# MoE expert loop: second-block one-hot built one pair ahead, next-pair gather moved to the second expert, output accumulation moved to the first

A Trainium2 kernel in raw Bass, reviewed for correctness before it was run.

## The reference

~~~python
import math
import jax, jax.numpy as jnp
from jax import lax
import numpy as np
D_MODEL = 1024
BATCH = 1
SEQ = 256
DEPTH = 1
N_META = 16
N_HEADS = 8
HEAD_DIM = 64
ATTN_WIDTH = N_HEADS * HEAD_DIM
IDX_HEADS = 8
IDX_DIM = 64
TOPK_MAX = 256
Q_BLOCK = 64
CONV_CH = 512
CONV_WIDTH = 31
N_BUCKETS = 32
MAX_DISTANCE = 128
N_EXPERTS = 32
TOP_K_EXPERTS = 4
D_FF = 1024
SWIGLU_LIMIT = 7.0
SWIGLU_ALPHA = 1.702
EPS = 1e-6
IDX_SCALE = (IDX_DIM ** -0.5) * (IDX_HEADS ** -0.5)
COL_Q = ATTN_WIDTH
COL_K = ATTN_WIDTH
COL_V = ATTN_WIDTH
COL_IQ = IDX_HEADS * IDX_DIM
COL_IK = IDX_DIM
COL_IW = IDX_HEADS
COL_GLU = 2 * CONV_CH
COL_GATE = 2 * D_MODEL
SPLIT_POINTS = (COL_Q,
                COL_Q + COL_K,
                COL_Q + COL_K + COL_V,
                COL_Q + COL_K + COL_V + COL_IQ,
                COL_Q + COL_K + COL_V + COL_IQ + COL_IK,
                COL_Q + COL_K + COL_V + COL_IQ + COL_IK + COL_IW,
                COL_Q + COL_K + COL_V + COL_IQ + COL_IK + COL_IW + COL_GLU)
IN_COLS = COL_Q + COL_K + COL_V + COL_IQ + COL_IK + COL_IW + COL_GLU + COL_GATE
kernel_name = "hybrid_dsa_conformer_moe_block"
def rmsnorm(x, g):
    xf = x.astype(jnp.float32)
    y = xf * lax.rsqrt(jnp.mean(xf * xf, axis=-1, keepdims=True) + EPS)
    return (y * g.astype(jnp.float32)).astype(x.dtype)
def t5_bucket(n):
    max_exact = N_BUCKETS // 2
    nf = jnp.maximum(n, 1).astype(jnp.float32)
    large = max_exact + (jnp.log(nf / max_exact) / math.log(MAX_DISTANCE / max_exact)
                         * (N_BUCKETS - max_exact)).astype(jnp.int32)
    large = jnp.minimum(large, N_BUCKETS - 1)
    return jnp.where(n < max_exact, n, large)
def sparse_attention(q, k, v, iq, ik, iw, rel_bias, topk):
    B, T = q.shape[0], q.shape[1]
    nb = -(-T // Q_BLOCK)
    Tp = nb * Q_BLOCK
    def to_blocks(a):
        a = jnp.pad(a, [(0, 0), (0, Tp - T)] + [(0, 0)] * (a.ndim - 2))
        return jnp.moveaxis(a.reshape((B, nb, Q_BLOCK) + a.shape[2:]), 1, 0)
    key_pos = jnp.arange(T, dtype=jnp.int32)
    starts = jnp.arange(nb, dtype=jnp.int32) * Q_BLOCK
    gather = jax.vmap(lambda kb, ib: kb[ib])
    def block(args):
        qb, iqb, iwb, start = args
        qpos = start + jnp.arange(Q_BLOCK, dtype=jnp.int32)
        s = jnp.einsum('bqhd,bsd->bqhs', iqb, ik).astype(jnp.float32)
        score = jnp.einsum('bqh,bqhs->bqs', iwb.astype(jnp.float32), jax.nn.relu(s)) * IDX_SCALE
        causal = key_pos[None, :] <= qpos[:, None]
        score = jnp.where(causal[None], score, -jnp.inf)
        _, sel = lax.top_k(score, topk)
        k_sel = gather(k, sel)
        v_sel = gather(v, sel)
        logits = jnp.einsum('bqhd,bqkhd->bhqk', qb, k_sel).astype(jnp.float32) * (HEAD_DIM ** -0.5)
        dist = qpos[None, :, None] - sel
        bias = rel_bias[t5_bucket(jnp.maximum(dist, 0))]
        logits = logits + jnp.moveaxis(bias, 3, 1).astype(jnp.float32)
        logits = jnp.where((dist >= 0)[:, None], logits, -jnp.inf)
        p = jax.nn.softmax(logits, axis=-1).astype(v.dtype)
        return jnp.einsum('bhqk,bqkhd->bqhd', p, v_sel)
    out = lax.map(block, (to_blocks(q), to_blocks(iq), to_blocks(iw), starts))
    out = jnp.moveaxis(out, 0, 1).reshape(B, Tp, N_HEADS * HEAD_DIM)
    return out[:, :T]
def conformer_conv(u, conv_w, conv_b, ln_g, ln_b, w_conv_out):
    a, g = jnp.split(u, 2, axis=-1)
    y = a * jax.nn.sigmoid(g)
    y = lax.conv_general_dilated(y, conv_w[:, None, :].astype(y.dtype), window_strides=(1,),
                                 padding=[(CONV_WIDTH - 1, 0)],
                                 dimension_numbers=('NWC', 'WIO', 'NWC'),
                                 feature_group_count=CONV_CH) + conv_b
    yf = y.astype(jnp.float32)
    mu = jnp.mean(yf, axis=-1, keepdims=True)
    var = jnp.mean(jnp.square(yf - mu), axis=-1, keepdims=True)
    yf = (yf - mu) * lax.rsqrt(var + EPS) * ln_g.astype(jnp.float32) + ln_b.astype(jnp.float32)
    y = jax.nn.silu(yf).astype(u.dtype)
    return y @ w_conv_out
def moe_ffn(h, w_router, b_router, w_ug, b_ug, w_down, b_down):
    B, T, D = h.shape
    hf = h.reshape(B * T, D)
    logits = (hf @ w_router + b_router).astype(jnp.float32)
    vals, idx = lax.top_k(logits, TOP_K_EXPERTS)
    gates = jax.nn.softmax(vals, axis=-1)
    combine = jnp.sum(jax.nn.one_hot(idx, N_EXPERTS, dtype=jnp.float32) * gates[..., None], axis=1)
    def expert(acc, params):
        wug, bug, wd, bd, c = params
        ug = hf @ wug + bug
        gate = jnp.minimum(ug[:, :D_FF], SWIGLU_LIMIT)
        up = jnp.clip(ug[:, D_FF:], -SWIGLU_LIMIT, SWIGLU_LIMIT)
        act = (up + 1.0) * gate * jax.nn.sigmoid(SWIGLU_ALPHA * gate)
        y = act @ wd + bd
        return acc + c[:, None].astype(y.dtype) * y, None
    acc, _ = lax.scan(expert, jnp.zeros_like(hf), (w_ug, b_ug, w_down, b_down, combine.T))
    return acc.reshape(B, T, D)
def setup_inputs(seed: int = 0) -> dict:
    key = jax.random.key(seed)
    ks = jax.random.split(key, 24)
    f32 = jnp.float32
    nrm = lambda k, shape, s: jax.random.normal(k, shape, f32) * s
    return {
        "x": nrm(ks[0], (BATCH, SEQ, D_MODEL), 1.0),
        "meta_tokens": nrm(ks[1], (N_META, D_MODEL), 1.0),
        "rel_bias": nrm(ks[2], (N_BUCKETS, N_HEADS), 0.5),
        "norm_mix": 1.0 + nrm(ks[3], (DEPTH, D_MODEL), 0.02),
        "w_in": nrm(ks[4], (DEPTH, D_MODEL, IN_COLS), D_MODEL ** -0.5),
        "b_gate": nrm(ks[5], (DEPTH, 2 * D_MODEL), 0.1),
        "w_attn_out": nrm(ks[6], (DEPTH, ATTN_WIDTH, D_MODEL), ATTN_WIDTH ** -0.5),
        "conv_w": nrm(ks[7], (DEPTH, CONV_WIDTH, CONV_CH), CONV_WIDTH ** -0.5),
        "conv_b": nrm(ks[8], (DEPTH, CONV_CH), 0.01),
        "conv_ln_g": 1.0 + nrm(ks[9], (DEPTH, CONV_CH), 0.02),
        "conv_ln_b": nrm(ks[10], (DEPTH, CONV_CH), 0.01),
        "w_conv_out": nrm(ks[11], (DEPTH, CONV_CH, D_MODEL), CONV_CH ** -0.5),
        "w_out": nrm(ks[12], (DEPTH, D_MODEL, D_MODEL), D_MODEL ** -0.5),
        "norm_ffn": 1.0 + nrm(ks[13], (DEPTH, D_MODEL), 0.02),
        "w_router": nrm(ks[14], (DEPTH, D_MODEL, N_EXPERTS), D_MODEL ** -0.5),
        "b_router": nrm(ks[15], (DEPTH, N_EXPERTS), 0.01),
        "w_up_gate": nrm(ks[16], (DEPTH, N_EXPERTS, D_MODEL, 2 * D_FF), D_MODEL ** -0.5),
        "b_up_gate": nrm(ks[17], (DEPTH, N_EXPERTS, 2 * D_FF), 0.01),
        "w_down": nrm(ks[18], (DEPTH, N_EXPERTS, D_FF, D_MODEL), D_FF ** -0.5),
        "b_down": nrm(ks[19], (DEPTH, N_EXPERTS, D_MODEL), 0.01),
        "norm_final": 1.0 + nrm(ks[20], (D_MODEL,), 0.02),
    }
def reference(x, meta_tokens, rel_bias, norm_mix, w_in, b_gate, w_attn_out, conv_w, conv_b,
              conv_ln_g, conv_ln_b, w_conv_out, w_out, norm_ffn, w_router, b_router,
              w_up_gate, b_up_gate, w_down, b_down, norm_final):
    B, S, D = x.shape
    topk = min(TOPK_MAX, S // 4)
    meta = jnp.broadcast_to(meta_tokens[None].astype(x.dtype), (B, N_META, D))
    h = jnp.concatenate([meta, x], axis=1)
    T = h.shape[1]
    for l in range(DEPTH):
        hn = rmsnorm(h, norm_mix[l])
        proj = hn @ w_in[l]
        q, k, v, iq, ik, iw, glu_in, gate_in = jnp.split(proj, SPLIT_POINTS, axis=-1)
        q = q.reshape(B, T, N_HEADS, HEAD_DIM)
        k = k.reshape(B, T, N_HEADS, HEAD_DIM)
        v = v.reshape(B, T, N_HEADS, HEAD_DIM)
        iq = iq.reshape(B, T, IDX_HEADS, IDX_DIM)
        y_a = sparse_attention(q, k, v, iq, ik, iw, rel_bias, topk) @ w_attn_out[l]
        y_b = conformer_conv(glu_in, conv_w[l], conv_b[l], conv_ln_g[l], conv_ln_b[l], w_conv_out[l])
        g_a, g_b = jnp.split(jax.nn.sigmoid(gate_in + b_gate[l]), 2, axis=-1)
        h = h + (g_a * y_a + g_b * y_b) @ w_out[l]
        h = h + moe_ffn(rmsnorm(h, norm_ffn[l]), w_router[l], b_router[l], w_up_gate[l],
                        b_up_gate[l], w_down[l], b_down[l])
    return rmsnorm(h, norm_final)[:, N_META:]
_drawn_inputs = setup_inputs
def setup_inputs(seed=0):
    import zlib
    import numpy as np
    out = dict(_drawn_inputs(seed))
    spreads = {}
    factors = {'conv_b': 4.287,
     'conv_ln_g': 3.755,
     'conv_ln_b': 8.0,
     'b_router': 3.087,
     'b_up_gate': 8.0,
     'b_down': 8.0,
     'norm_final': 2.952}
    for name, (base, spread) in spreads.items():
        noise = np.random.default_rng([zlib.crc32(name.encode()), seed]).standard_normal(out[name].shape)
        drawn = base * np.exp(spread * noise) if base else spread * noise
        out[name] = __import__('jax').numpy.asarray(drawn.astype(out[name].dtype))
    for name, factor in factors.items():
        out[name] = (out[name] * factor).astype(out[name].dtype)
    return out
~~~

## The kernel before

This version passed the check below.

Parts that the change does not touch are left out, as marked.

~~~python
from contextlib import ExitStack
import numpy as np
import concourse.bass as bass
from concourse import mybir
F32 = mybir.dt.float32
I32 = mybir.dt.int32
U32 = mybir.dt.uint32
ALU = mybir.AluOpType
ACT = mybir.ActivationFunctionType
AX_X = mybir.AxisListType.X
P = 128
META = 16
D = 1024
KD = D // P
SEQ = 256
QT = SEQ // P
T = META + SEQ
HEADS = 8
DH = 64
HP = HEADS // 2
TOPK = 64
IDX_SCALE = (64 ** -0.5) * (8 ** -0.5)
CH = 512
CT = CH // P
TAPS = 31
NB = 32
E = 32
FF = 1024
CAP = 64
PASS_CAP = 2 * CAP
PASSES = SEQ // PASS_CAP
PAIRS = E // 2
EPS = 1e-6
FAR = -1.0e30
TAKEN = -3.0e38
NTOE = 2 * T - 1
C_Q, C_K, C_V, C_IQ, C_IK, C_IW, C_GLU, C_GATE = 0, 512, 1024, 1536, 2048, 2112, 2120, 3144
UNIT_COLS = 256
SLOT = 2048
KEY0 = [0, META, META + P]
KEYN = [META, P, P]
SEEN = [META + P, T]
FRONT = [("in", C_GLU + CH), ("in", C_GLU), ("in", C_GLU + CH + UNIT_COLS), ("in", C_GLU + UNIT_COLS),
# ... lines 44 to 48 left out
NF = len(FRONT)
UP_UNITS, DOWN_UNITS = KD, FF // P
PAIR_UNITS = 2 * UP_UNITS + DOWN_UNITS
BODY_UNITS = 2 * PAIR_UNITS
RING = 12
assert BODY_UNITS % RING == 0
TURNS = BODY_UNITS // RING
V_MIX, V_FFN, V_CB, V_LG, V_LB, V_BG = 0, 8, 16, 20, 24, 28
V_ROWS = 44
# ... lines 58 to 61 left out
def layer(nc, x, meta, rel_bias, norm_mix, w_in, b_gate, w_attn_out, conv_w, conv_b, ln_g, ln_b,
          w_conv_out, w_out, norm_ffn, w_router, b_router, w_ug, b_ug, w_down, b_down, norm_final,
          bucket_rows, order_rows, out):
    with ExitStack() as ctx:
        def sb(name, shape, dt=F32):
            return ctx.enter_context(nc.sbuf_tensor(name, shape, dt))
        def sem(name):
            return ctx.enter_context(nc.semaphore(name))
# ... lines 70 to 166 left out
        dram_toe = nc.dram_tensor("toeplitz_rows", (P, HEADS, NTOE), F32, kind="Internal").ap()
        ps = [ctx.enter_context(nc.psum_tensor(f"bank{i}", [P, 512], F32)) for i in range(8)]
# ... lines 169 to 282 left out
        NT = len(tiles)
        U_AO, U_CO, U_WO = 21, 23, 25
# ... lines 285 to 289 left out
        CONSTS = 13 + PASSES + 1
# ... lines 291 to 385 left out
        def _(act):
# ... lines 387 to 396 left out
            for i in (2, 0, 1):
                act.wait_ge(x_loaded[i] if i < QT else meta_loaded, 16)
                rows = x_nat[:, i, :] if i < QT else meta_nat[0:META, :]
                n = P if i < QT else META
# ... lines 401 to 418 left out
            def read_tile(n):
# ... lines 420 to 428 left out
                elif kind == "ik" and i == 0:
                    act.wait_ge(pool_done, CONSTS)
                    nc.scalar.copy(ik_half[0:64, 0, :], bank[0:64, 0:T]).then_inc(idx_ready, 1)
                    ins = nc.scalar.copy(iw_t[64:72, :], bank[64:72, META:T])
                elif kind == "ik":
# ... lines 434 to 436 left out
                elif kind == "k":
                    nc.scalar.copy(k_half[0:64, 2 * i, :], bank[0:64, 0:T]).then_inc(idx_ready, 1)
                    ins = nc.scalar.copy(k_half[64:128, 2 * i + 1, :], bank[64:128, 0:T])
                elif kind == "v":
# ... lines 441 to 544 left out
            for signal in (sig_ready[1], actt_ready[1], givet_ready[1], y_act, y_more_act):
                act.sem_inc(signal, 1)
            def expert(g, b, e, blocks):
                n = 4 * g + (2 * b + e)
                for q in range(blocks):
                    act.wait_ge(gate_read[q], n + (1 + q))
                    act.wait_ge(act_ready[0], n + (1 + q))
                    act.wait_ge(act_ready[1], n + 1)
# ... lines 553 to 555 left out
                    nc.scalar.copy(act_t[q][:, e].rearrange("p (h j) n -> p j h n", h=2),
                                   (gate_ps, t0_ps)[q][:, :].rearrange("p (j h n) -> p j h n", j=4, h=2)
                                   ).then_inc(actt_ready[q], 1)
                    if (q, e) == (0, 1):
                        act.wait_ge(givet_ps_ready[0], 2 * g + (b + 1))
                        nc.scalar.copy(give_t, up_ps[:, 0:SEQ]).then_inc(givet_ready[0], 1)
                if blocks == 2:
                    act.wait_ge(givet_ps_ready[1], n + 2)
                    nc.scalar.copy(give_more_t[:, e], t1_ps[:, :].rearrange("p (c t) -> p c t", c=2)
                                   ).then_inc(givet_ready[1], 1)
                else:
                    for signal in (sig_ready[1], actt_ready[1], givet_ready[1]):
                        act.wait_ge(signal, n + 1)
                        act.sem_inc(signal, 1)
            with act.Fori(0, n_bodies) as g:
# ... lines 571 to 593 left out
        def _(dve):
# ... lines 595 to 601 left out
            for signal in (meta_loaded, *x_loaded):
                dve.wait_ge(signal, 16)
            link(nc.vector.reciprocal(stat[:, 6:8], stat[:, 3:5]))
            link(nc.vector.reciprocal(stat[0:META, 8:9], stat[0:META, 5:6]))
            for i in range(3):
                n = P if i < QT else META
                rows = x_nat[:, i, :] if i < QT else meta_nat[0:META, :]
                nc.vector.tensor_scalar(x_scaled[0:n, i, :], rows, stat[0:n, 6 + i:7 + i], None,
                                        ALU.mult).then_inc(scaled_ready, 1)
# ... lines 611 to 629 left out
            for m in range(QT * HEADS):
# ... lines 631 to 635 left out
                nc.vector.scalar_tensor_tensor(
                    out=score[:, i, 0:w], in0=relu[:, m % 2, 0:w], scalar=iw[:, i, h:h + 1],
                    in1=(score if h else seen_bias)[:, i, 0:w], op0=ALU.mult,
                    op1=ALU.add).then_inc(relu_used, 1)
            dve.wait_ge(relu_used, QT * HEADS)
# ... lines 641 to 650 left out
            def convolve():
                for j in range(TAPS):
                    for c in range(CT):
                        src = glu[:, c, META + j:META + j + SEQ]
                        if j == 0:
                            ins = nc.vector.tensor_scalar(conv[:, c, :], src, cw[:, c, 0:1],
                                                          vec[:, V_CB + c:V_CB + c + 1], ALU.mult, ALU.add)
                        else:
                            ins = nc.vector.scalar_tensor_tensor(
                                out=conv[:, c, :], in0=src, scalar=cw[:, c, j:j + 1],
# ... lines 661 to 701 left out
            softmax_scale(1)
            for half in range(2):
                for k in range(KD):
                    n = NT + half * KD + k
                    dve.wait_ge(tile_ready, n + 1)
                    if half == 0:
                        dve.wait_ge(tile_act, NT - 4)
                        nc.vector.tensor_tensor(merged[:, k, :], ps[n % 4][:, 0:SEQ], gates[:, k, :],
                                                ALU.mult).then_inc(tile_dve, 1)
                    else:
                        nc.vector.tensor_tensor(gates[:, KD + k, :], ps[n % 4][:, 0:SEQ],
                                                gates[:, KD + k, :], ALU.mult).then_inc(tile_dve, 1)
# ... lines 714 to 721 left out
            for i in range(QT):
                if i == 0:
                    dve.wait_ge(h2_ps_ready, 1)
                else:
                    dve.wait_ge(unit_used, NF)
                for c in range(2):
# ... lines 728 to 769 left out
            def experts_at(n):
                return [dve.value_load(order_of[0:1, bass.ds(n + e, 1)], min_val=0, max_val=E * PASSES + 1)
                        for e in range(2)]
            def one_hot(experts, q, dst, weighted, signal):
                for i in range(QT):
                    for e in range(2):
                        nc.vector.tensor_scalar(
                            dst[:, i, e * CAP:(e + 1) * CAP], number[:, q * CAP:(q + 1) * CAP],
                            place[:, i, bass.ds(experts[e], 1)],
                            weight[:, i, bass.ds(experts[e], 1)] if weighted else None,
                            ALU.is_equal, *([ALU.mult] if weighted else [])).then_inc(signal, 1)
            def plan_pick(experts, bank):
                one_hot(experts, 0, pick[0], False, pick_ready)
                for e in range(2):
                    nc.vector.tensor_copy(choose[0:E, bank, e * CAP:(e + 1) * CAP],
                                          ident[0:E, bass.ds(experts[e] % E, 1)].broadcast_to([E, CAP])
                                          ).then_inc(pick_ready, 1)
            def copy_picked(dst, q, value):
                dve.wait_ge(gather_ready[q], value)
                for j, src in enumerate((t0_ps, t1_ps)):
                    g_ffn = vec[:, V_FFN + 4 * j:V_FFN + 4 * j + 4].unsqueeze(2).broadcast_to([P, 4, P])
                    nc.vector.tensor_tensor(dst[:, 4 * j:4 * j + 4, :],
                                            src[:, :].rearrange("p (k n) -> p k n", k=4), g_ffn,
                                            ALU.mult).then_inc(picked_ready[q], 1)
            plan_pick([0, 1], 0)
            dve.wait_ge(weight_ps_ready, 1)
            link(nc.vector.tensor_copy(rank[:, 3 * E:3 * E + 1], ps[0][0:E, SEQ:SEQ + 1]))
            per_expert = ps[5][:, QT * E:(QT + 1) * E]
            dve.wait_ge(router_loaded, 48)
            link(nc.vector.scalar_tensor_tensor(out=rank[:, 0:E], in0=ps[5][0:E, QT * E:(QT + 1) * E],
                                                scalar=float(E), in1=rank_rows[:, 0:E],
                                                op0=ALU.mult, op1=ALU.add))
            link(nc.vector.scalar_tensor_tensor(out=rank[:, 3 * E + 1:3 * E + 2], in0=rank[:, 3 * E:3 * E + 1],
                                                scalar=float(E), in1=rank_rows[:, 2 * E + 1:2 * E + 2],
                                                op0=ALU.mult, op1=ALU.add))
            link(nc.vector.tensor_scalar(rank[:, E:2 * E], rank[:, 0:E], rank[:, 3 * E + 1:3 * E + 2], None,
                                         ALU.is_gt))
            link(nc.vector.tensor_reduce(rank[:, 3 * E + 2:3 * E + 3], rank[:, E:2 * E], AX_X, ALU.add))
            nc.vector.tensor_scalar(rank[:, 2 * E:3 * E], rank_rows[:, E:2 * E], rank[:, 3 * E + 2:3 * E + 3],
                                    None, ALU.is_equal).then_inc(rank_ready, 1)
            nc.vector.tensor_copy(combine_t[:], ps[0][0:E, 0:SEQ]).then_inc(ct_ready, 1)
            link(nc.vector.tensor_reduce(counts[:, 0:1], per_expert, AX_X, ALU.max))
            link(nc.vector.tensor_scalar(counts[:, 4:5], counts[:, 0:1], float(PASS_CAP),
                                         float(PAIRS // 2), ALU.is_gt, ALU.mult))
            link(nc.vector.tensor_scalar(bodies[:], counts[:, 4:5], float(PAIRS // 2), None, ALU.add))
            copy_picked(picked[:, 0], 0, 1)
            dve.wait_ge(order_ps_ready, 1)
            for q in range(PASSES):
                link(nc.vector.tensor_scalar(two_blocks[0:1, q * E:(q + 1) * E], ps[4][0:1, E:2 * E],
                                             float(q * PASS_CAP + CAP), None, ALU.is_gt), behind=1)
                link(nc.vector.tensor_scalar(order_of[0:1, q * E + 2:(q + 1) * E], ps[4][0:1, 2:E],
                                             float(q * E), None, ALU.add), behind=1)
            link(nc.vector.memset(counts[:, 7:8], 0.0))
            nc.vector.memset(counts[:, 6:7], 0.0).then_inc(plan_ready, 1)
            for q in range(1, PASSES):
                link(nc.vector.tensor_scalar(place[:, :, q * E:(q + 1) * E], place[:, :, 0:E],
                                             -float(q * PASS_CAP), None, ALU.add), behind=1)
            for q in range(PASSES):
                link(nc.vector.tensor_copy(weight[:, :, q * E:(q + 1) * E], combine_w[:]), behind=1)
            link(nc.vector.memset(counts[:, 7:8], 0.0))
            dve.wait_ge(plan_ready, 1)
            for signal, n in ((pick2_ready, 1), (give2_ready, 1), (picked_ready[1], 1), (gate_read[1], 1),
                              (clipped[0], 2), (clipped[1], 2), (act_ready[0], 1), (act_ready[1], 1),
                              (y_dve, 1), (y_more_dve, 1)):
                dve.sem_inc(signal, n)
            n_bodies = dve.value_load(bodies[0:1, 0:1], min_val=PAIRS // 2,
                                      max_val=PASSES * PAIRS // 2)
            dve.wait_ge(give_zeroed, 4)
            def count_on(signal, before, n):
                dve.wait_ge(signal, before)
                dve.sem_inc(signal, n)
            def expert(g, b, e, blocks, which):
                if blocks == 2:
                    for i in range(QT):
                        for c in range(2):
                            at = c * P + c * CAP
                            expert_at = bass.ds(which, 1)
                            nc.vector.tensor_scalar(
                                give_more[e][:, i, at:at + CAP], number[:, CAP:2 * CAP],
                                place[:, i, expert_at], weight[:, i, expert_at],
                                ALU.is_equal, ALU.mult).then_inc(give2_ready, 1)
                n = 4 * g + (2 * b + e)
                for q in range(blocks):
                    dve.wait_ge(unit_used, g * BODY_UNITS + (NF + b * PAIR_UNITS + (e + 1) * UP_UNITS))
                    gate, lin = ((gate_ps, up_ps), (t0_ps, t1_ps))[q]
                    nc.vector.tensor_scalar(glu_steps[:, 0, :], gate[:, :], 7.0, None,
                                            ALU.min).then_inc(gate_read[q], 1)
                    dve.wait_ge(act_ready[0], n + (1 + q))
                    dve.wait_ge(act_ready[1], n + 1)
# ... lines 859 to 861 left out
                    nc.vector.scalar_tensor_tensor(
                        out=glu_steps[:, 2, :], in0=glu_steps[:, 2, :], scalar=1.0, in1=glu_steps[:, 0, :],
                        op0=ALU.add, op1=ALU.mult).then_inc(clipped[q], 1)
                    dve.wait_ge(clipped[q], 2 * n + 4)
                    dve.wait_ge(sig_ready[q], n + (1 + q))
                    nc.vector.tensor_tensor(glu_steps[:, 3, :], glu_steps[:, 2, :], glu_steps[:, 1, :],
                                            ALU.mult).then_inc(act_ready[q], 1)
                if blocks == 1:
                    count_on(give2_ready, 4 * n + 1, 4)
                    count_on(gate_read[1], n + 1, 1)
                    count_on(clipped[1], 2 * n + 2, 2)
                    count_on(act_ready[1], n + 1, 1)
            with dve.Fori(0, n_bodies) as g:
                for b in range(2):
                    two = [dve.value_load(two_blocks[0:1, bass.ds(4 * g + (2 * b + e), 1)], min_val=0, max_val=1)
                           for e in range(2)]
                    now, then = experts_at(4 * g + 2 * b), experts_at(4 * g + (2 * b + 2))
                    with dve.If(two[0] + two[1] > 0):
                        one_hot(now, 1, pick[1], False, pick2_ready)
                        copy_picked(picked2, 1, 2 * g + (b + 2))
                    with dve.Else():
                        count_on(pick2_ready, 8 * g + (4 * b + 1), 4)
                        count_on(picked_ready[1], 4 * g + (2 * b + 1), 2)
                    one_hot(now, 0, give, True, pick_ready)
                    plan_pick(then, 1 - b)
                    for e in range(2):
                        with dve.If(two[e] > 0):
                            expert(g, b, e, 2, now[e])
                        with dve.Else():
                            expert(g, b, e, 1, now[e])
                        if e == 0:
                            copy_picked(picked[:, 1 - b], 0, 2 * g + (b + 2))
                    dve.wait_ge(unit_used, g * BODY_UNITS + (NF + (b + 1) * PAIR_UNITS))
                    nc.vector.tensor_copy(y_pair[:, 512:1024], t1_ps[:, :]).then_inc(y_dve, 1)
                    with dve.If(two[1] > 0):
                        nc.vector.tensor_copy(y_more[:, 1, :], up_ps[:, :]).then_inc(y_more_dve, 1)
                    with dve.Else():
                        count_on(y_more_dve, 2 * g + (b + 1), 1)
            dve.wait_ge(combined, 1)
            for i in range(QT):
                for c in range(2):
                    part = h2[:, i, c * 512:(c + 1) * 512]
                    nc.vector.tensor_tensor(part, acc[2 * i + c][:, :], part, ALU.add).then_inc(sum_ready, 1)
            dve.wait_ge(fin_root, 1)
            nc.vector.reciprocal(stat[:, 6:8], stat[:, 8:10]).then_inc(sum_ready, 1)
            dve.wait_ge(sum_ready, 5)
            dve.wait_ge(gfin_loaded, 16)
            for i in range(QT):
                nc.vector.scalar_tensor_tensor(out=x_nat[:, i, :], in0=h2[:, i, :], scalar=stat[:, 6 + i:7 + i],
                                               in1=gfin, op0=ALU.mult, op1=ALU.mult).then_inc(fin_ready, 1)
        @block.tensor
        def _(pe):
# ... lines 914 to 936 left out
            def project(n):
                kind, i, u, c = tiles[n]
                if n >= 4:
                    pe.wait_ge(*read_by(n - 4))
                bank = ps[n % 4]
                if kind == "v":
                    ws = [front_unit(u + j, UNIT_COLS) for j in range(2)]
                    for j, w in enumerate(ws):
                        for k in range(KD):
                            ins = mm(bank[0:KEYN[i], j * UNIT_COLS:(j + 1) * UNIT_COLS],
                                     hn[:, k, KEY0[i]:KEY0[i] + KEYN[i]], w[:, k, :],
                                     start=(k == 0), stop=(k == KD - 1))
                elif kind == "ik":
                    w = front_unit(u, C_GLU - C_IK)
                    rows = slice(0, 72) if i == 0 else slice(64, 128)
                    cols = slice(0, 72) if i == 0 else slice(0, 64)
                    for k in range(KD):
                        ins = mm(bank[rows, 0:T], w[:, k, cols], hn[:, k, :], start=(k == 0), stop=(k == KD - 1))
                else:
                    w = front_unit(u, UNIT_COLS)
                    t0 = 0 if kind in ("g", "a", "k") else META
                    for k in range(KD):
                        ins = mm(bank[:, 0:T - t0], w[:, k, c:c + P], hn[:, k, t0:T],
                                 start=(k == 0), stop=(k == KD - 1))
                ins.then_inc(tile_ready, 1)
                nxt = tiles[n + 1][2] if n + 1 < NT else U_AO
                if nxt != u:
                    pe.wait_ge(tile_ready, n + 1)
# ... lines 965 to 1017 left out
            def attend(i):
                r0 = 0 if i == 0 else 5
                pe.wait_ge(prob_ready, i + 1)
                pe.wait_ge(logit_ready, QT * HEADS)
                r = r0
                for s in range(2 + i):
                    for half in range(2):
                        if r >= 4:
                            pe.wait_ge(attn_copied, r - 3)
                        for j in range(4):
                            ins = nc.tensor.transpose(
                                ps[4 + r % 4][0:KEYN[s], j * P:(j + 1) * P],
                                probs[i][:, 4 * half + j, KEY0[s]:KEY0[s] + KEYN[s]], ident[:])
                        ins.then_inc(attn_ps_ready, 1)
                        r += 1
                pe.wait_ge(attn_copied, r)
                bank = ps[4 + r % 4]
                for h in range(HEADS):
                    for s in range(2 + i):
                        ins = mm(bank[(h % 2) * DH:(h % 2 + 1) * DH, (h // 2) * P:(h // 2 + 1) * P],
                                 v_sb[0:KEYN[s], s, h * DH:(h + 1) * DH], probs_t[0:KEYN[s], s, h, :],
                                 start=(s == 0), stop=(s == 1 + i))
                ins.then_inc(attn_ps_ready, 1)
            attend(0)
            attend(1)
            for half, (u, src) in enumerate(((U_AO, attn), (U_CO, conv))):
                ws = [front_unit(u + j, D, 2) for j in range(2)]
                if half == 0:
                    pe.wait_ge(attn_copied, 12)
                else:
                    pe.wait_ge(conv_out_ready, 1)
                for k in range(KD):
                    n = NT + half * KD + k
                    pe.wait_ge(*read_by(n - 4))
                    for q in range(4):
                        ins = mm(ps[n % 4][:, 0:SEQ], ws[q // 2][:, q % 2, k * P:(k + 1) * P], src[:, q, :],
                                 start=(q == 0), stop=(q == 3))
                    ins.then_inc(tile_ready, 1)
                pe.wait_ge(tile_ready, NT + (half + 1) * KD)
                pe.sem_inc(unit_used, 2)
            pe.wait_ge(attn_copied, 12)
            ws = [front_unit(U_WO + j, D, 2) for j in range(KD // 2)]
            for i in range(QT):
                for k in range(KD):
                    if i == 0:
                        pe.wait_ge(merged_ready, 2 * (k + 1))
                    for c in range(2):
                        ins = mm(ps[4 + 2 * i + c][:, :], merged[:, k, i * P:(i + 1) * P],
                                 ws[k // 2][:, k % 2, c * 512:(c + 1) * 512], start=(k == 0), stop=(k == KD - 1))
                    if i == 1 and k % 2:
                        ins.then_inc(unit_used, 1)
                    elif k == KD - 1:
                        ins.then_inc(h2_ps_ready, 1)
            for i in range(QT):
# ... lines 1072 to 1074 left out
                for k in range(KD):
                    c0 = (k % 2) * SEQ + i * P
                    ins = nc.tensor.transpose(ps[k // 2][:, c0:c0 + P], h_scaled[:, i, k * P:(k + 1) * P],
                                              ident[:])
                    if i == 1 and k % 2:
                        ins.then_inc(hst_ready, 1)
            pe.wait_ge(router_loaded, 48)
# ... lines 1082 to 1087 left out
            for i in range(QT):
                o = ps[4][:, i * E:(i + 1) * E]
                mm(o, ones[0:1, :], br_sb[:], start=True, stop=False)
                if i == 0:
                    pe.wait_ge(rpart_copied, 1)
                    pe.wait_ge(fold_ready, 1)
                ins = mm(o, rpart[:, i * P:(i + 1) * P], fold[:], start=False, stop=True)
            ins.then_inc(rlog_ready, 1)
            pe.wait_ge(choice_ready, 1)
            mm(ps[5][:, 0:E], before[:], chosen[:, 0, :], start=True, stop=True)
            mm(ps[5][:, E:2 * E], ones[:], chosen[:, 0, :], start=True, stop=False)
            mm(ps[5][:, E:2 * E], before[:], chosen[:, 1, :], start=False, stop=True)
            mm(ps[5][:, 2 * E:3 * E], ones[:], chosen[:, 0, :], start=True, stop=False)
            mm(ps[5][:, 2 * E:3 * E], ones[:], chosen[:, 1, :], start=False, stop=True).then_inc(place_ps_ready, 1)
            pe.wait_ge(weight_ready, 1)
            for i in range(QT):
# ... lines 1104 to 1107 left out
            def gather(q):
                for k in range(KD):
                    for i in range(QT):
                        ins = mm((t0_ps, t1_ps)[k // 4][:, (k % 4) * P:(k % 4 + 1) * P],
                                 h_scaled[:, i, k * P:(k + 1) * P], pick[q][:, i, :],
                                 start=(i == 0), stop=(i == QT - 1))
                ins.then_inc(gather_ready[q], 1)
# ... lines 1115 to 1123 left out
            for i in range(QT):
                for c in range(2):
                    mm(acc[2 * i + c][:, :], combine_t[:, i * P:(i + 1) * P], bd_sb[:, c * 512:(c + 1) * 512],
                       start=True, stop=False, skip_group_check=True)
            for signal in (gather_ready[1], actt_ps_ready[1], givet_ps_ready[1]):
                pe.sem_inc(signal, 1)
            pe.wait_ge(plan_ready, 1)
            n_bodies = pe.value_load(bodies[0:1, 0:1], min_val=PAIRS // 2,
                                     max_val=PASSES * PAIRS // 2)
            def unit(g, b, j):
                u = NF + b * PAIR_UNITS + j
                pe.wait_ge(slot_loaded[slot_of(u)], g * (16 * TURNS) + 16 * (loads_before(u) + 1))
                return ring[:, slot_of(u), :]
            def count_on(signal, before):
                pe.wait_ge(signal, before)
                pe.sem_inc(signal, 1)
            def add_outputs(n):
                for i, c in [(i, c) for i in range(QT) for c in range(2)][slice(0, 3) if n == 3 else slice(3, 4)]:
                    ins = mm(acc[2 * i + c][:, :], give_t[:, i * P:(i + 1) * P],
                             y_pair[:, c * 512:(c + 1) * 512], start=False, stop=False, skip_group_check=True)
                return ins
            def expert(g, b, e, blocks):
                n = 4 * g + (2 * b + e)
                pe.wait_ge(clipped[0], 2 * n + 2)
                if e == 1 and blocks == 2:
                    pe.wait_ge(actt_ready[1], n + 1)
                    pe.wait_ge(givet_ready[1], n + 1)
                    pe.wait_ge(picked_ready[0], 4 * g + (2 * b + 4))
                outs = [(q, c, ((gate_ps, up_ps), (t0_ps, t1_ps))[q][c // 2], c % 2)
                        for q in range(blocks) for c in range(4)]
                for q, c, bank, half in outs[::-1]:
                    if e == 1 and (q, c) == (0, 1):
                        pe.wait_ge(actt_ready[0], n)
                    mm(bank[half * CAP:(half + 1) * CAP, :], choose[0:E, b, e * CAP:(e + 1) * CAP],
                       bu_sb[:, c * 512:(c + 1) * 512], start=True, stop=False)
                for k in range(UP_UNITS):
                    w = unit(g, b, e * UP_UNITS + k)
                    for q, c, bank, half in outs:
                        tokens = (picked[:, b], picked2)[q]
                        ins = mm(bank[half * CAP:(half + 1) * CAP, :], tokens[:, k, e * CAP:(e + 1) * CAP],
                                 w[:, c * 512:(c + 1) * 512], start=False, stop=(k == UP_UNITS - 1))
                    ins.then_inc(unit_used, 1)
                if e == 1:
                    add_outputs(3)
                def transpose_act(q):
                    pe.wait_ge(act_ready[q], n + 2)
                    for j in range(4):
                        ins = nc.tensor.transpose((gate_ps, t0_ps)[q][:, j * P:(j + 1) * P],
                                                  glu_steps[:, 3, j * P:(j + 1) * P], ident[:])
                    ins.then_inc(actt_ps_ready[q], 1)
                def transpose_give():
                    add_outputs(1)
                    for i in range(QT):
                        ins = nc.tensor.transpose(up_ps[:, i * P:(i + 1) * P], give[:, i, :], ident[:])
                    ins.then_inc(givet_ps_ready[0], 1)
                if blocks == 2:
                    transpose_act(0)
                    if e == 1:
                        transpose_give()
                    pe.wait_ge(clipped[1], 2 * n + 4)
                if e == 0:
                    pe.wait_ge(pick_ready, 20 * g + (6 + 10 * (b + 1)))
                    gather(0)
                if blocks == 1:
                    transpose_act(0)
                    if e == 1:
                        transpose_give()
                    count_on(actt_ps_ready[1], n + 1)
                    count_on(givet_ps_ready[1], n + 1)
                else:
                    if e == 0:
                        pe.wait_ge(picked_ready[0], 4 * g + (2 * b + 4))
                    transpose_act(1)
                    pe.wait_ge(give2_ready, 4 * n + 5)
                    for c in range(2):
                        for i in range(QT):
                            ins = nc.tensor.transpose(t1_ps[:, c * SEQ + i * P:c * SEQ + (i + 1) * P],
                                                      give_more[e][:, i, c * P:(c + 1) * P], ident[:])
                    ins.then_inc(givet_ps_ready[1], 1)
            def down(g, b, more):
                if more:
                    pe.wait_ge(givet_ready[0], 2 * g + (b + 1))
                for f in range(DOWN_UNITS):
                    if f % 2 == 0:
                        both = [unit(g, b, 2 * UP_UNITS + f + e).rearrange("p (f n) -> p f n", f=2)
                                for e in range(2)]
                    for c, bank in enumerate((t0_ps, t1_ps)):
                        for e in range(2):
                            ins = mm(bank[e * CAP:(e + 1) * CAP, :], act_t[0][:, e, f, :],
                                     both[e][:, f % 2, c * 512:(c + 1) * 512],
                                     start=(f == 0), stop=(f == DOWN_UNITS - 1))
                    for e in more:
                        bank = (gate_ps, up_ps)[e]
                        for c in range(2):
                            ins = mm(bank[c * CAP:(c + 1) * CAP, :], act_t[1][:, e, f, :],
                                     both[e][:, f % 2, c * 512:(c + 1) * 512],
                                     start=(f == 0), stop=(f == DOWN_UNITS - 1))
                    if f % 2:
                        ins.then_inc(unit_used, 2)
                if not more:
                    pe.wait_ge(givet_ready[0], 2 * g + (b + 1))
                for e in more:
                    pe.wait_ge((y_more_act, y_more_dve)[e], 2 * g + (b + 2))
                    for i in range(QT):
                        for c in range(2):
                            ins = mm(acc[2 * i + c][:, :], give_more_t[:, e, c, i * P:(i + 1) * P],
                                     y_more[:, e, :], start=False, stop=False, skip_group_check=True)
            with pe.Fori(0, n_bodies) as g:
                for b in range(2):
                    two = [pe.value_load(two_blocks[0:1, bass.ds(4 * g + (2 * b + e), 1)], min_val=0, max_val=1)
                           for e in range(2)]
                    for signal in (y_act, y_dve, y_more_act, y_more_dve):
                        pe.wait_ge(signal, 2 * g + (b + 1))
                    with pe.If(two[0] + two[1] > 0):
                        pe.wait_ge(pick2_ready, 8 * g + (4 * b + 5))
                        gather(1)
                        pe.wait_ge(picked_ready[1], 4 * g + (2 * b + 3))
                    with pe.Else():
                        count_on(gather_ready[1], 2 * g + (b + 1))
                    pe.wait_ge(picked_ready[0], 4 * g + (2 * b + 2))
                    for e in range(2):
                        with pe.If(two[e] > 0):
                            expert(g, b, e, 2)
                        with pe.Else():
                            expert(g, b, e, 1)
                    pe.wait_ge(actt_ready[0], 4 * g + (2 * b + 2))
                    pe.wait_ge(actt_ready[1], 4 * g + (2 * b + 3))
                    pe.wait_ge(givet_ready[1], 4 * g + (2 * b + 3))
                    pe.wait_ge(picked_ready[0], 4 * g + (2 * b + 4))
                    which = two[0] + 2 * two[1]
                    with pe.If(which < 2):
                        with pe.If(which < 1):
                            down(g, b, [])
                        with pe.Else():
                            down(g, b, [0])
# ... lines 1259 to 1266 left out
            pe.wait_ge(y_dve, 2 * n_bodies + 1)
            add_outputs(3)
            add_outputs(1).then_inc(combined, 1)
def bucket_rows():
    j = np.arange(NTOE)
# ... lines 1272 to 1296 left out
def kernel(**inputs):
# ... lines 1298 to 1303 left out
    whole = ("meta_tokens", "rel_bias", "norm_final")
    nc = bacc.Bacc("TRN2", target_bir_lowering=False, num_devices=1)
    arrays, args = {}, []
    for name in order:
        v = a[name] if name in whole else a[name][0]
        arrays["in_" + name] = v
        args.append(nc.dram_tensor("in_" + name, v.shape, F32, kind="ExternalInput").ap())
    arrays["in_bucket_rows"] = bucket_rows()
    args.append(nc.dram_tensor("in_bucket_rows", (NB + 1, NTOE), F32, kind="ExternalInput").ap())
    arrays["in_order_rows"] = order_rows()
    args.append(nc.dram_tensor("in_order_rows", (E, 2 * E + 2), F32, kind="ExternalInput").ap())
    args.append(nc.dram_tensor("out", (SEQ, D), F32, kind="ExternalOutput").ap())
# ... lines 1316 to 1319 left out
~~~

## The change

The change takes work off the start of each expert pair. The selection matrix for a pair's second token block, `pick[1]`, is now always built one pair earlier, so the tensor engine can run `gather(1)` as soon as a pair begins, and the wait for its copy moves behind the first bias matmuls. The previous pair's `add_outputs` moves into the first expert, where it fills the wait for the activation. The next pair's `gather(0)` and its copy move into the second expert.

~~~diff
--- before.py
+++ after.py
@@ -791,8 +791,9 @@
                     nc.vector.tensor_tensor(dst[:, 4 * j:4 * j + 4, :],
                                             src[:, :].rearrange("p (k n) -> p k n", k=4), g_ffn,
                                             ALU.mult).then_inc(picked_ready[q], 1)
             plan_pick([0, 1], 0)
+            one_hot([0, 1], 1, pick[1], False, pick2_ready)
             dve.wait_ge(weight_ps_ready, 1)
             link(nc.vector.tensor_copy(rank[:, 3 * E:3 * E + 1], ps[0][0:E, SEQ:SEQ + 1]))
             per_expert = ps[5][:, QT * E:(QT + 1) * E]
             dve.wait_ge(router_loaded, 48)
@@ -827,9 +828,9 @@
             for q in range(PASSES):
                 link(nc.vector.tensor_copy(weight[:, :, q * E:(q + 1) * E], combine_w[:]), behind=1)
             link(nc.vector.memset(counts[:, 7:8], 0.0))
             dve.wait_ge(plan_ready, 1)
-            for signal, n in ((pick2_ready, 1), (give2_ready, 1), (picked_ready[1], 1), (gate_read[1], 1),
+            for signal, n in ((give2_ready, 1), (picked_ready[1], 1), (gate_read[1], 1),
                               (clipped[0], 2), (clipped[1], 2), (act_ready[0], 1), (act_ready[1], 1),
                               (y_dve, 1), (y_more_dve, 1)):
                 dve.sem_inc(signal, n)
             n_bodies = dve.value_load(bodies[0:1, 0:1], min_val=PAIRS // 2,
@@ -876,21 +877,20 @@
                     two = [dve.value_load(two_blocks[0:1, bass.ds(4 * g + (2 * b + e), 1)], min_val=0, max_val=1)
                            for e in range(2)]
                     now, then = experts_at(4 * g + 2 * b), experts_at(4 * g + (2 * b + 2))
                     with dve.If(two[0] + two[1] > 0):
-                        one_hot(now, 1, pick[1], False, pick2_ready)
                         copy_picked(picked2, 1, 2 * g + (b + 2))
                     with dve.Else():
-                        count_on(pick2_ready, 8 * g + (4 * b + 1), 4)
                         count_on(picked_ready[1], 4 * g + (2 * b + 1), 2)
                     one_hot(now, 0, give, True, pick_ready)
                     plan_pick(then, 1 - b)
+                    one_hot(then, 1, pick[1], False, pick2_ready)
                     for e in range(2):
                         with dve.If(two[e] > 0):
                             expert(g, b, e, 2, now[e])
                         with dve.Else():
                             expert(g, b, e, 1, now[e])
-                        if e == 0:
+                        if e == 1:
                             copy_picked(picked[:, 1 - b], 0, 2 * g + (b + 2))
                     dve.wait_ge(unit_used, g * BODY_UNITS + (NF + (b + 1) * PAIR_UNITS))
                     nc.vector.tensor_copy(y_pair[:, 512:1024], t1_ps[:, :]).then_inc(y_dve, 1)
                     with dve.If(two[1] > 0):
@@ -1147,52 +1147,60 @@
                 pe.wait_ge(clipped[0], 2 * n + 2)
                 if e == 1 and blocks == 2:
                     pe.wait_ge(actt_ready[1], n + 1)
                     pe.wait_ge(givet_ready[1], n + 1)
-                    pe.wait_ge(picked_ready[0], 4 * g + (2 * b + 4))
                 outs = [(q, c, ((gate_ps, up_ps), (t0_ps, t1_ps))[q][c // 2], c % 2)
                         for q in range(blocks) for c in range(4)]
-                for q, c, bank, half in outs[::-1]:
+                for q, c, bank, half in (outs if e == 0 else outs[::-1]):
                     if e == 1 and (q, c) == (0, 1):
                         pe.wait_ge(actt_ready[0], n)
+                    if e == 0 and (q, c) == (1, 0):
+                        pe.wait_ge(picked_ready[1], 4 * g + (2 * b + 3))
                     mm(bank[half * CAP:(half + 1) * CAP, :], choose[0:E, b, e * CAP:(e + 1) * CAP],
                        bu_sb[:, c * 512:(c + 1) * 512], start=True, stop=False)
+                if e == 0 and blocks == 1:
+                    pe.wait_ge(picked_ready[1], 4 * g + (2 * b + 3))
                 for k in range(UP_UNITS):
                     w = unit(g, b, e * UP_UNITS + k)
                     for q, c, bank, half in outs:
                         tokens = (picked[:, b], picked2)[q]
                         ins = mm(bank[half * CAP:(half + 1) * CAP, :], tokens[:, k, e * CAP:(e + 1) * CAP],
                                  w[:, c * 512:(c + 1) * 512], start=False, stop=(k == UP_UNITS - 1))
                     ins.then_inc(unit_used, 1)
-                if e == 1:
+                if e == 0:
                     add_outputs(3)
                 def transpose_act(q):
                     pe.wait_ge(act_ready[q], n + 2)
                     for j in range(4):
                         ins = nc.tensor.transpose((gate_ps, t0_ps)[q][:, j * P:(j + 1) * P],
                                                   glu_steps[:, 3, j * P:(j + 1) * P], ident[:])
                     ins.then_inc(actt_ps_ready[q], 1)
                 def transpose_give():
-                    add_outputs(1)
                     for i in range(QT):
                         ins = nc.tensor.transpose(up_ps[:, i * P:(i + 1) * P], give[:, i, :], ident[:])
                     ins.then_inc(givet_ps_ready[0], 1)
                 if blocks == 2:
                     transpose_act(0)
-                    if e == 1:
+                    if e == 0:
+                        add_outputs(1)
+                    else:
                         transpose_give()
                     pe.wait_ge(clipped[1], 2 * n + 4)
-                if e == 0:
+                if e == 1:
+                    pe.wait_ge(actt_ready[1], n + 1)
+                    pe.wait_ge(givet_ready[1], n + 1)
                     pe.wait_ge(pick_ready, 20 * g + (6 + 10 * (b + 1)))
                     gather(0)
                 if blocks == 1:
                     transpose_act(0)
-                    if e == 1:
+                    if e == 0:
+                        add_outputs(1)
+                    else:
                         transpose_give()
                     count_on(actt_ps_ready[1], n + 1)
                     count_on(givet_ps_ready[1], n + 1)
                 else:
-                    if e == 0:
+                    if e == 1:
                         pe.wait_ge(picked_ready[0], 4 * g + (2 * b + 4))
                     transpose_act(1)
                     pe.wait_ge(give2_ready, 4 * n + 5)
                     for c in range(2):
@@ -1234,11 +1242,10 @@
                            for e in range(2)]
                     for signal in (y_act, y_dve, y_more_act, y_more_dve):
                         pe.wait_ge(signal, 2 * g + (b + 1))
                     with pe.If(two[0] + two[1] > 0):
-                        pe.wait_ge(pick2_ready, 8 * g + (4 * b + 5))
+                        pe.wait_ge(pick2_ready, 8 * g + (4 * b + 4))
                         gather(1)
-                        pe.wait_ge(picked_ready[1], 4 * g + (2 * b + 3))
                     with pe.Else():
                         count_on(gather_ready[1], 2 * g + (b + 1))
                     pe.wait_ge(picked_ready[0], 4 * g + (2 * b + 2))
                     for e in range(2):
~~~

## The check

The check is the build for the chip, then a run in the instruction-level simulator with its race detector on. The run must end, and the outputs must be finite and agree with the reference within bounds. The ways it can end:

A. it passes
B. a data race: two accesses to the same memory (SBUF, PSUM or DRAM) that nothing orders, a PSUM bank conflict among them
C. a semaphore race: a wait that different increments can meet, or an increment or clear that is not ordered with a wait and can change what the wait sees
D. deadlock or hang: instructions wait on each other for ever, whether the build finds the cycle, the simulator stops, or the run times out
E. NaN or inf turns up in an output or on the way
F. wrong values: finite, but they differ from the reference by more than the check allows
G. a read of memory that was never written or still holds another tile's data, or an access out of bounds
H. the build refuses the kernel: no space, an operand or instruction that the hardware rules do not allow, or a check of the builder such as low-precision accumulation
I. the chip stops the program with an error

## The review, before the run

**`pick2_ready` counts.** The prologue `one_hot` adds 4 and each trip adds 4 more. The `sem_inc` of 1 and the `count_on` are both gone. Trip (g,b) needs the picks written one trip earlier, which is 4 + 4(2g+b) = `8 * g + (4 * b + 4)`. This gives 4, 8, 12 and matches.

**`pick[1]` reuse.** DVE rewrites it after the If.
- If the pair has a second block, `copy_picked(picked2, 1, 2g+b+2)` has already waited for `gather(1)` to finish.
- If not, `gather(1)` did not run in this trip, and an earlier trip's read was waited for then.
- DVE's own overwrites are separated by its waits on `plan_ready` and `clipped`.
- Experts [0, 1] in the prologue match those of the first `plan_pick`. `then` indexes `place` exactly as `plan_pick(then, …)` already did, including on the last trip.

**t0/t1 on the first trip.** `pick2_ready` ≥ 4 is now met before the prologue `copy_picked` reads t0/t1, and `picked_ready[0]` is waited for only after `gather(1)`. PE has already waited for `plan_ready`, whose memset follows that copy on DVE, so this is closed. On later trips, `picked_ready[0]` before `down` and `y_act`/`y_dve` at the top of the trip cover it.

**`picked_ready[1]`.** It starts at 1 and gains 2 per trip in either branch, so 4g+2b+3 is right. Both forms of expert 0 wait for it. With two blocks the wait comes at (1,0), before any write to t0/t1; the forward order touches only gate/up before that. With one block it comes before the k loop, so a two-block expert 1 is covered too.

**gate/up at expert 0.** Earlier readers are closed by `clipped[0]` ≥ 2n+2, `actt_ready[0]` before `down`, `givet_ready[0]` inside `down`, and the `y_more` waits.

**`gather(0)` in expert 1.** `actt_ready[1]` and `givet_ready[1]` ≥ n+1 show that ACT has read expert 0's transposes out of t0/t1. With two blocks, `clipped[1]` ≥ 2n+4 shows that DVE has read this expert's outputs. `picked_ready[0]` ≥ 4g+2b+4 then precedes `transpose_act(1)`. `pick_ready` still reaches 20g+6+10(b+1). `pick[0]` is rewritten only after DVE's wait on `gather_ready[0]`.

**Deadlock.** For a two-block expert 1, PE waits for DVE's copy before `transpose_act(1)`. DVE reaches that copy once its q=1 work ends, which needs ACT's second sigmoid. ACT needs `transpose_act(0)` and `transpose_give()`, both issued earlier. There is no cycle. In the one-block form, `gather(0)` needs only expert 0's finished work.

**`add_outputs` in expert 0.** It runs once per pair in either branch. The previous `y_pair` is covered by `y_act`/`y_dve`, and the previous `give_t` by the wait in `down`. ACT's rewrite of `give_t` follows `givet_ps_ready[0]`, which is later in PE order. The `acc` banks have no other reader until `combined`.

**Least trusted place: trip 0.** `add_outputs` now reads the initial `give_t` and `y_pair` at n=0, where `clipped[0]` ≥ 2 is only the seed. DVE seeds its semaphores before `dve.wait_ge(give_zeroed, 4)`. The new `picked_ready[1]` ≥ 3 wait is by itself enough to cover this, though it need not be the first wait that does, because the count reaches 3 only inside DVE's loop, after that wait. It holds if `give_zeroed` covers both tensors, whose zeroing is in lines not shown. The other unseen point is whether `pick[1]` overlays a router temporary that is still live at its new, earlier first write.

**`give`, `choose`, `picked2`, `give_more`.** Safe through DVE's `unit_used` wait at the end of each pair.

**Shapes, numerics and build.** Operand shapes are unchanged. The bias starts use separate 64-partition halves; the Trainium skill's PSUM page says a start clears bits per bank and quadrant, so their order does not matter.

A 86%, B 5%, C 2%, D 3%, E 1%, F 1%, G 1%, H 1%, I 0%.

Forecast: A

## The result

The version passed the check.

## An earlier try

An earlier version of this change failed with a data race:

~~~text
PsumBankConflict: PSUM bank conflict (core 0): PE WRITE(bank6) and the earlier Activation READ(bank6) both use PSUM bank 6, partitions 0-31, and nothing orders them: the earlier instruction is Activation instruction #156 and engine PE is only synchronized with Activation instructions through #155. Two engines may not access one 2048-byte PSUM bank within the same 32-partition quadrant at the same time, reads included and whether or not their bytes overlap (here partitions 0-127 on Activation and 0-127 on PE): the bank is one single-ported RAM per partition and the hardware does not arbitrate. On trn2 the NEFF runs to completion and NRT reports TRAINIUM_NC_ERROR_TYPE_PSUM_COLLISION (NRT_EXEC_COMPLETED_WITH_ERR, code 1004), a colliding read can return corrupted data and a colliding Activation or DVE write is mostly dropped; measured for every pairing of a PE write, an Activation read or write and a DVE read or write in one block, clean across quadrants and across banks. Order the two with a semaphore wait, or put them on different banks. (neuron-cc's scheduler fences such pairs, in a pass concourse does not run; Tile serializes the accesses to each PSUM bank.)
[cut]
~~~

From that version to this one:

~~~diff
--- before.py
+++ after.py
@@ -1180,18 +1180,20 @@
                     ins.then_inc(givet_ps_ready[0], 1)
                 if blocks == 2:
                     transpose_act(0)
                     if e == 0:
                         add_outputs(1)
                     else:
                         transpose_give()
                     pe.wait_ge(clipped[1], 2 * n + 4)
                 if e == 1:
+                    pe.wait_ge(actt_ready[1], n + 1)
+                    pe.wait_ge(givet_ready[1], n + 1)
                     pe.wait_ge(pick_ready, 20 * g + (6 + 10 * (b + 1)))
                     gather(0)
                 if blocks == 1:
                     transpose_act(0)
                     if e == 0:
                         add_outputs(1)
                     else:
                         transpose_give()
                     count_on(actt_ps_ready[1], n + 1)
~~~

## Which parts matter

Each of these was run through the same check:

- the change without its part at lines 1181 to 1189 (from `if e == 1:`) of the kernel before: gave wrong values ("output 0 (1, 256, 1024): relative error 1.488e-01 (under 2e-2 is asked for); farthest at (0, 136, 549): -2.801618814468384 for -7.056506156921387")
- the change without its part at lines 1194 to 1240 (from `if e == 0:`) of the kernel before: deadlocked ("DeadlockException: Deadlock detected! / simulate(): machine quiescent with 42 timeline(s) still parked — deadlock: /   core 0 I-1382: parked on SemWait { wait: SyncWait { sync_type: semaphore, id: 196, ant_name: Some("gate_read"), wait_mode: sem_ge_reg, wait_value: None, wait_reg: Some("Activation_tmp_1364") }, receive_overhead_ns: 4 }")

## Why

The change moves three things: the building of `pick[1]` one pair ahead of `gather(1)`, `gather(0)` into expert 1, and `add_outputs` into expert 0.

**`gather(0)` against ScalarE's reads of t0/t1.** In expert 1, PE now overwrites both banks while ACT may still be copying expert 0's transposes out of them. These lines stand before the gather:

`pe.wait_ge(actt_ready[1], n + 1)`
`pe.wait_ge(givet_ready[1], n + 1)`

Both signals are seeded with 1 and gain 1 per expert, so n + 1 means that expert n−1 has made its copies out of t0/t1 on ACT, if it has any. The earlier try lacked only these lines and stopped with "PE WRITE(bank6) and the earlier Activation READ(bank6)".

A two-block expert 1 already made both waits at its start. The new lines therefore add ordering only on the one-block path, and ACT copies from t0/t1 there only if expert 0 had two blocks. By that reasoning the failing pair was mixed, and bank 6 is t0 or t1. The bank map is not printed, and which of the two copies was instruction #156 stays open.

**`pick2_ready`.** The prologue adds 4 and each trip adds 4, so `8 * g + (4 * b + 4)` is exact. The run without lines 1194 to 1240 restored 8g + 4b + 5 and deadlocked.

In code order, PE's wait on `pick2_ready` stands before `gather(1)`. On DVE, `copy_picked(picked2, 1, …)`, which waits for `gather_ready[1]`, stands before the in-loop `one_hot(then, 1, …)`. So at a two-block pair PE waits for one increment more than has been given while DVE, with 8g + 4b + 4 given, waits for PE's gather.

The same run also restored a `picked_ready[0]` wait in expert 0, ahead of expert 1's matmuls. DVE's copy now follows its own expert 1, which needs those matmuls, so that wait would close a second cycle. By code order the `pick2_ready` wait comes first. The printed message shows only an Activation wait on `gate_read`. All the restored waits lie on two-block branches, so the inputs do contain a two-block pair.

**`add_outputs` once per pair.** Expert 0 issues three banks after the up matmuls and the fourth in either branch. The run without lines 1181 to 1189 lost the in-loop `add_outputs(1)`, because `transpose_give` no longer held it. Its worst error is at (0, 136, 549). Row 136 gives i = 1 and column 549 gives c = 1, which is `slice(3, 4)`, the bank left out.

That run also kept `gather(0)` in expert 0 while DVE copied after expert 1. On a two-block pair the gathered values would be overwritten before the copy. How much of the error came from that is not separated.

**`picked_ready[1]`.** It is seeded with 1 and gains 2 per trip, so 4g + 2b + 3 is right. With two blocks the wait falls at (1, 0) of the forward order, before any of expert 0's writes to t0/t1. Keeping `outs[::-1]` in expert 0 would write t1 before that wait while DVE may be reading it (not run).

**Trip 0.** `add_outputs` reads the initial `give_t` and `y_pair`. `picked_ready[1]` reaches 3 only inside DVE's loop, after `dve.wait_ge(give_zeroed, 4)`. Dropping the one-block form of the wait was not run, and the zeroing is in lines left out.

**Circular waits in a two-block expert 1.** PE's wait on `picked_ready[0]` stands after `transpose_act(0)` and `transpose_give()`. ACT and DVE need those two to finish the second block before DVE's copy, so no cycle forms.

## On a chip

No chip run is shown. The simulator pass covers the branches that this routing took; another draw could choose other mixes of one-block and two-block experts. The Trainium skill's PSUM page says the hardware does not arbitrate bank collisions and that a colliding read near the edge of the overlap can be wrong without any error, so a path not exercised here could fail quietly.

## The review in hindsight

The forecast was right. The deciding step was the one on `gather(0)`: "`actt_ready[1]` and `givet_ready[1]` ≥ n+1 show that ACT has read expert 0's transposes out of t0/t1." The earlier try without those two lines failed with a PE-against-Activation bank conflict, so the review had found the guard that matters.

The count "4 + 4(2g+b) = `8 * g + (4 * b + 4)`" was also right. The run with the old value, restored together with other waits, deadlocked.

One real weakness is the ranking. The review put trip 0 as least trusted and treated the `gather(0)` waits as one line among several. It did not say that a one-block expert 1 after a two-block expert 0 depends on them alone. `if e == 1 and blocks == 2:` at the top of `expert` shows this, since the one-block form skips the earlier pair of waits.

On `add_outputs`, "once per pair in either branch" was the right check. The run that dropped `add_outputs(1)` gave wrong values with the worst error in that very bank.

## What to carry to other kernels

When a PSUM write moves to a later stage of a loop body, list the readers of that bank between the old place and the new one, on every combination of branches; a wait inside one branch does not protect the other. When a producer moves one trip ahead, recompute each wait value from the seed and the increments per trip, because a wait one too high can close a cycle. When an accumulation call moves between helpers, count its calls per trip on each path: a run that lacked one call, with another part undone as well, gave finite but wrong values, farthest off in that call's bank.
